# A change to a kernel

A Trainium2 kernel in raw Bass. Each change is traced through the code before it is run; then its result is given, and at the end why.

## The inputs

From the reference program:

~~~python
D_MODEL = 1024
BATCH = 1
SEQ = 256
DEPTH = 2
DEC_BATCH = 8
DEC_SEQ = 4
PAST_LEN = 2048
PAGE_SIZE = 128
RET_HEADS = 4
RET_DK = 64
RET_DV = 128
ML_HEADS = 4
ML_DH = 128
CONV_W = 4
RW_HEADS = 8
RW_DH = 64
RW_LORA_W = 64
RW_LORA_A = 64
RW_LORA_G = 128
RET_W = RET_HEADS * RET_DV
ML_W = ML_HEADS * ML_DH
RW_W = RW_HEADS * RW_DH
BRANCH_W = RET_W
N_BRANCH = 3
RW_COLS = 3 * RW_W + RW_LORA_W + RW_LORA_A + RW_LORA_G
IN_SPLITS = (RET_HEADS * RET_DK, RET_HEADS * RET_DK, RET_W, RET_W,
             ML_W, ML_W, ML_HEADS, ML_HEADS, ML_W,
             RW_COLS, N_BRANCH * D_MODEL)
RW_SPLITS = (RW_W, RW_W, RW_W, RW_LORA_W, RW_LORA_A, RW_LORA_G)
N_IN = sum(IN_SPLITS)
D_FF = 2816
N_EXPERTS = 8
TOP_K = 2
D_FF_EXPERT = 1408
N_DENSE = (DEPTH + 1) // 2
N_MOE = DEPTH // 2
CHUNK = 128
NORM_EPS = 1e-6
GN_EPS = 1e-5
RW_GN_EPS = 64e-5
ROPE_BASE = 10000.0
RW_DECAY_SCALE = 0.606531
kernel_name = 'hybrid_retention_mlstm_rwkv7_moe_step'
~~~

The reference program's inputs, by name, type and shape:

~~~text
x_prompt: float32 [1, 256, 1024]
x_sample: float32 [8, 4, 1024]
state_ret: float32 [2, 8, 4, 64, 128]
state_mlstm_C: float32 [2, 8, 4, 128, 128]
state_mlstm_n: float32 [2, 8, 4, 128]
state_mlstm_m: float32 [2, 8, 4]
state_mlstm_conv: float32 [2, 8, 3, 512]
state_rwkv: float32 [2, 8, 8, 64, 64]
state_rwkv_shift: float32 [2, 8, 1792]
norm_mix: float32 [2, 1024]
w_in: float32 [2, 1024, 7944]
ret_gn: float32 [2, 512]
ml_conv_w: float32 [2, 4, 512]
ml_conv_b: float32 [2, 512]
ml_wq: float32 [2, 4, 128, 128]
ml_wk: float32 [2, 4, 128, 128]
ml_bi: float32 [2, 4]
ml_bf: float32 [2, 4]
ml_gn: float32 [2, 512]
ml_skip: float32 [2, 512]
rw_mu: float32 [2, 1792]
rw_w0: float32 [2, 512]
rw_w2: float32 [2, 64, 512]
rw_a0: float32 [2, 512]
rw_a2: float32 [2, 64, 512]
rw_g2: float32 [2, 128, 512]
rw_kk: float32 [2, 512]
rw_ka: float32 [2, 512]
rw_rk: float32 [2, 512]
rw_gn_w: float32 [2, 512]
rw_gn_b: float32 [2, 512]
w_branch: float32 [2, 3, 512, 1024]
w_out: float32 [2, 1024, 1024]
norm_ffn: float32 [2, 1024]
ffn_w_gate: float32 [1, 1024, 2816]
ffn_w_up: float32 [1, 1024, 2816]
ffn_w_down: float32 [1, 2816, 1024]
moe_router: float32 [1, 1024, 8]
moe_w_gate: float32 [1, 8, 1024, 1408]
moe_w_up: float32 [1, 8, 1024, 1408]
moe_w_down: float32 [1, 8, 1408, 1024]
final_norm: float32 [1024]
~~~

## The kernel

This version passes the check below. Parts that the changes do not touch are left out, as marked.

~~~python
from contextlib import ExitStack
import concourse.bass as bass
import numpy as np
from concourse import mybir
F32 = mybir.dt.float32
ACT = mybir.ActivationFunctionType
ALU = mybir.AluOpType
AX_X = mybir.AxisListType.X
P = 128
DEPTH = 2
D = 1024
KT = D // P
TP, SB, ST = 256, 8, 4
TS = SB * ST
T = TP + TS
# ... lines 16 to 24 left out
NE = 8
NDENSE = 2
MB = 128
MAXB = -(-T // MB)
MAXEXTRA = (2 * T - 1) // MB
# ... lines 30 to 38 left out
NORM_EPS, GN_EPS, RW_GN_EPS = 1e-6, 1e-5, 64e-5
# ... lines 40 to 58 left out
for _n, _w in (("ident", 128), ("ones", 128), ("swap", 128), ("cent128", 128), ("cent64", 128), ("ones64", 128),
# ... lines 60 to 66 left out
def shape_constants():
# ... lines 68 to 73 left out
    put("ones", np.ones((P, P)))
# ... lines 75 to 97 left out
    for name, ok in (("p", np.ones((CH, CH), bool)), ("s", blk)):
# ... lines 99 to 126 left out
PLAN_N = 2 * (NE + MAXEXTRA + 1) + 1
# ... lines 128 to 162 left out
    def __init__(self, sem, per_layer=1):
        self.sem, self.per = sem, per_layer
# ... lines 165 to 168 left out
        self.sem, self.whole, self.offset = whole.sem, whole, offset
# ... lines 170 to 190 left out
    def after(self, passes, turns, padded=0):
# ... lines 192 to 199 left out
PLACES = [("norm", 24), ("shift", 24), ("lora", 10), ("square", 12), ("bonus", 24), ("pre", 12), ("gram", 6), ("first", 24)]
# ... lines 201 to 222 left out
def build(nc, a, o):
    with ExitStack() as ctx:
        def sb(name, shape):
            return ctx.enter_context(nc.sbuf_tensor(name, shape, F32))
        def sig(name, per_layer=1):
            return Signal(ctx.enter_context(nc.semaphore(name)), per_layer)
        ps = ctx.enter_context(nc.psum_tensor("ps", [P, 8, 512], F32))
        X = sb("X", [P, KT, T])
        xn = sb("xn", [P, KT, T])
# ... lines 232 to 238 left out
        rstd = sb("rstd", [P, T])
# ... lines 240 to 261 left out
        def C(name, w, rows=P, off=0):
            return con[0:rows, CON[name] + off:CON[name] + off + w]
        def V(l, name, j=0):
            return vec[:, l, VEC[name] + j:VEC[name] + j + 1]
        norm_sq = at(4158, KT, T)
# ... lines 267 to 334 left out
        xt = at(7000, 3, D)
# ... lines 336 to 340 left out
        yg = at(13560, D)
        comb, posb = at(14600, NE, T), at(16904, NE, T)
        pcon = at(19208, NPC)
        lg, top, gt, eq, cum, ex, posn = (at(20100 + 24 * k, 3, NE) for k in range(7))
        cnt, cnt2 = at(20270, 3), at(20274, 3)
        crow, prow = at(20300, T), at(20600, T)
        slots_n = (MAXB - 1) * NE
        need, rank = at(20900, slots_n), at(20916, slots_n)
        hits, hits2 = at(20940, MAXEXTRA, slots_n), at(21020, MAXEXTRA, slots_n)
        draft = at(21100, PLAN_N)
        plan = ctx.enter_context(nc.sbuf_tensor("plan", [1, PLAN_N], mybir.dt.int32))
        def PCON(name, w, rows=P, off=0):
            return pcon[0:rows, PC[name] + off:PC[name] + off + w]
        slot_ld = [sig(f"slot_loaded{s}") for s in range(RING)]
        slot_fr = [sig(f"slab_used{s}") for s in range(RING)]
        ld_con, ld_x, ld_lw, ld_hist = sig("ld_con"), sig("ld_x"), sig("ld_lw"), sig("ld_hist")
# ... lines 357 to 363 stand in the diff
        gate_v, gate_s = sig("gate_rows_vector", 2), sig("gate_rows_scalar", 3)
        u_abs, lf_ok = Part(gate_v, 0), Part(gate_v, 1)
        u_exp, gr_ok, er_ok = Part(gate_s, 0), Part(gate_s, 1), Part(gate_s, 2)
        ml_col, ml_colv = sig("ml_col"), sig("ml_colv")
        mqk_p, mqk_e, kdec_ok = sig("mqk_p", 11), sig("mqk_e", 11), sig("kdec_ok")
        ml_bc, ml_wl, ml_ex, ml_pw = sig("ml_bc", 4), sig("ml_wl", 4), sig("ml_ex", 4), sig("ml_pw", 4)
        ml_s = sig("ml_scores", 4)
        ml_nd, ml_ad, ml_h = sig("ml_nd", 4), sig("ml_ad", 4), sig("ml_h", 4)
        ml_cp, ml_cpe, ml_kb, ml_sc, ml_sca = sig("ml_cp"), sig("ml_cpe"), sig("ml_kb", 8), sig("ml_sc", 8), sig("ml_sca", 8)
        ml_out, co_ok, so_ok = sig("ml_out"), sig("conv_out_ok"), sig("shift_out_ok")
        hn_c, hn_s, hn_x, hn_v = sig("hn_c", 12), sig("hn_s", 12), sig("hn_x", 12), sig("hn_v", 12)
        hn_r, hn_q, hn_y = sig("hn_r", 3), sig("hn_q", 3), sig("hn_y", 3)
        r_sw, r_qr, r_kt, r_ktd = sig("r_sw", 4), sig("r_qr"), sig("r_kt", 3), sig("r_ktd", 3)
        r_sc, r_pw, r_o, r_oe = sig("r_sc", 4), sig("r_pw", 4), sig("r_o", 4), sig("r_oe", 4)
# ... lines 378 to 395 left out
        f_out, x_mix = sig("f_out", 4), sig("x_mix", 8)
        g_done, s_done, h_done = sig("g_done"), sig("s_done"), sig("h_done")
        y_done = sig("y_done")
# ... lines 399 to 406 left out
        sc_p, sc_e = sig("scatter_p"), sig("scatter_e")
        ETURNS, EPAD = FT + DSL, -(FT + DSL) % RING
        CREDIT_H, CREDIT_Y = 3, 2
        TOK = ((0, P), (P, P), (TP, TS))
        block = ctx.enter_context(nc.Block())
        @block.sync
        def _(sp):
            turns = Turns()
            def load(turns, src, width):
                s, n = turns.take()
                if not isinstance(n, int) or n > 0:
                    sp.wait_ge(slot_fr[s].sem, n)
                sp.dma_start(ring[:, s, 0:width], src).then_inc(slot_ld[s].sem, 16)
            sp.dma_start(X[:, :, :], a["x"]).then_inc(ld_x.sem, 16)
            sp.dma_start(con[:, :], a["con"]).then_inc(ld_con.sem, 16)
            sp.dma_start(vec[:, :, :], a["vec"]).then_inc(ld_con.sem, 16)
            sp.dma_start(gate_bias[:, :, :], a["bias"]).then_inc(ld_con.sem, 16)
            sp.dma_start(m0[:, :, :], a["m0"]).then_inc(ld_con.sem, 16)
# ... lines 425 to 431 stand in the diff
                with sp.Fori(0, len(UNITS) // 4) as j:
                    inner = turns.loop(j, 4)
                    for k in range(4):
                        slab = a["mix"][l, bass.ds(j * 4 + (len(EARLY) + k), 1), :, 0:12 * P]
                        load(inner, slab.rearrange("a p n -> p (a n)"), 12 * P)
                turns.after(len(UNITS) // 4, 4)
                for k in range(4):
                    load(turns, a["mix"][l, len(EARLY) + len(UNITS) + k], SLOT)
                if l == 0:
                    with sp.Fori(0, NDENSE) as e:
                        inner = turns.loop(e, FT + KT, 1)
                        for f in range(FT):
                            load(inner, a["gu"][bass.ds(e * FT + f, 1)].rearrange("a p n -> p (a n)"), SLOT)
                        for d in range(KT):
                            load(inner, a["down"][bass.ds(e * KT + d, 1)].rearrange("a p n -> p (a n)"), FT * P)
                    turns.after(NDENSE, FT + KT, 1)
                    continue
                def expert(i, e):
                    inner = turns.loop(i, ETURNS, EPAD)
                    for f in range(FT):
                        load(inner, a["egu"][bass.ds(e * FT + f, 1)].rearrange("a p n -> p (a n)"), SLOT)
                    for k in range(DSL):
                        width = D * len(DOWN[k])
                        load(inner, a["edown"][bass.ds(e * DSL + k, 1), :, 0:width].rearrange("a p n -> p (a n)"), width)
                sp.wait_ge(*rw_y(l))
                sp.dma_start(pcon, a["pcon"]).then_inc(ld_con.sem, 16)
                expert(0, 0)
                sp.wait_ge(*plan_ok(0))
# ... lines 460 to 466 stand in the diff
        def _(pe):
            turns = Turns()
            mm = pe.matmul
            def slab(turns):
                s, n = turns.take()
# ... lines 472 to 482 stand in the diff
                    kind, j = GROUPS[n]
                    if n >= 4:
                        pe.wait_ge(*evac(l, n - 3))
                    bank = ps[:, n % 4, :]
                    if kind in ("mi", "mf"):
                        if kind == "mi":
                            pe.wait_ge(ld_lw.sem, 16 * (l + 1))
                        off = LW["if"] + (4 if kind == "mf" else 0)
                        for k in range(KT):
                            last = mm(bank[0:NH, 0:T], lw[:, off + 8 * k:off + 8 * k + 4], xn[:, k, :],
                                      start=(k == 0), stop=(k == KT - 1))
                        last.then_inc(proj.sem, 1)
                        continue
                    tokens = kind in ("mv", "rv")
                    piece, part, is_last = piece_of(kind, j)
                    if current[0] != (l, kind, piece):
                        current[0], current[1] = (l, kind, piece), slab(turns)
                    s = current[1]
                    for k in range(KT):
                        if tokens:
                            c0, m = TOK[part]
# ... lines 504 to 509 stand in the diff
                    if is_last:
                        last.then_inc(slot_fr[s].sem, 1)
                    else:
                        last.then_inc(proj.sem, 1)
            def head_norm(q, src, sq, centre, ones):
                for j in range(4):
                    last = mm(ps[:, 4 + j, 0:T], centre, src[:, j, :], start=True, stop=True)
                    last.then_inc(hn_c.sem, 1)
                for j in range(4):
                    pe.wait_ge(hn_s.sem, 4 * q + j + 1)
                    pe.wait_ge(hn_x.sem, 4 * q + j + 1)
                    mm(ps[:, 4 + j, 0:T], ones, sq[:, j, :], start=True, stop=True).then_inc(hn_v.sem, 1)
            def mlstm_columns(l):
                pe.wait_ge(*gr_ok(l))
                for i, (c0, m) in enumerate(TOK):
                    for r in range(2):
                        last = pe.transpose(ps[0:m, 4, 8 * i + 4 * r:8 * i + 4 * r + 4],
                                            (rows[0:NH, 0, c0:c0 + m], rows[0:NH, 3, c0:c0 + m])[r],
                                            C("ident", NH, NH))
# ... lines 529 to 543 left out
            def mlstm_head(l, h):
# ... lines 545 to 561 left out
                for bank, part in ((7, "num"), (4, "den")):
                    def left(i):
                        rows_ = TOK[i][1]
                        return mvt[0:rows_, i, P * h:P * h + P] if part == "num" else C("ones", P, rows_)
# ... lines 566 to 575 left out
                    else:
                        mm(ps[:, bank, TP:T], C("ones", P), nq, start=False, stop=True,
                           skip_group_check=True).then_inc(ml_nd.sem, 1)
            def mlstm_state(l):
# ... lines 580 to 585 left out
                for h in range(NH):
                    for i in range(2):
                        last = mm(ps[:, 5, h:h + 1], mkt[:, i, P * h:P * h + P], C("ones", 1),
                                  start=(i == 0), stop=(i == 1))
                last.then_inc(ml_cp.sem, 1)
                for b in range(SB):
# ... lines 592 to 594 left out
                    for h in range(NH):
                        mm(ps[:, 6 + b % 2, P * h:P * h + P], kb[0:TS, b % 2, P * h:P * h + P],
                           mvt[0:TS, 2, P * h:P * h + P], start=True, stop=True)
                        last = mm(ps[:, 5, 8 + NH * b + h:9 + NH * b + h], kb[0:TS, b % 2, P * h:P * h + P],
                                  C("ones", 1, TS), start=True, stop=True)
# ... lines 600 to 602 left out
            def retention_rotate(l):
                pe.wait_ge(*evac(l, through("rk")))
                for j in range(4):
                    mm(ps[:, 4 + j, 0:T], C("swap", P), rqk[:, j, :], start=True, stop=True).then_inc(r_sw.sem, 1)
            def retention_keys(l):
                pe.wait_ge(*r_qr(l))
                for i, (c0, m) in enumerate(TOK):
                    for j in range(2):
                        last = pe.transpose(ps[0:m, 4 + i, P * j:P * j + P], qr[:, 2 + j, c0:c0 + m], C("ident", P))
# ... lines 612 to 663 left out
            def rwkv_prepare(l):
# ... lines 665 to 678 left out
                for j in range(4):
                    mm(ps[:, 4 + j, 0:T], C("ones64", P), rw_e1[:, j, :], start=True, stop=True)\
# ... lines 681 to 683 left out
                for j in range(4):
                    mm(ps[:, 4 + j, 0:T], C("ones64", P), rw_e2[:, j, :], start=True, stop=True)\
                        .then_inc(w_bo.sem, 1)
                fill(l, 24)
                for c in range(NC):
                    w = CH if c < NC - 1 else TS
                    for j in range(4):
                        last = pe.transpose(ps[0:w, 2 + c % 2, P * j:P * j + P], zs[:, 8 + j, CH * c:CH * c + w],
                                            C("ident", P))
# ... lines 693 to 722 left out
            def rwkv_invert(l):
# ... lines 724 to 726 left out
                for m in range(len(LEVELS)):
# ... lines 728 to 744 left out
                    if m < len(LEVELS) - 1:
                        for q in range(5):
# ... lines 747 to 749 left out
                            for k in range(4):
                                u = 4 * q + k
                                last = pe.transpose(ps[0:CH, 2 + q, P * k:P * k + P], Xc[:, u, :],
                                                    C("ident", P))
                            last.then_inc(w_t.sem, 1)
                        fill(l, 2)
            def rwkv_tokens(l):
                fill(l, 1)
                pe.wait_ge(*w_pe(l, 15))
                for c in range(NC):
                    for j in range(NP4):
                        last = pe.transpose(ps[:, 2 + c, P * j:P * j + P], BK[:, j, c, :], C("ident", P))
# ... lines 762 to 774 left out
            def rwkv_chunk(l, c):
# ... lines 776 to 794 left out
                if sample:
                    pe.wait_ge(*w_cxe(l))
                    for j in range(NP4):
                        last = pe.transpose(ps[0:TS, 7, P * j:P * j + P], CX[:, j, 0, :], C("ident", P))
# ... lines 799 to 840 left out
            def unit_gate(l, s, bank, k0, k1):
                for k in range(k0, k1):
                    last = mm(ps[:, bank, 0:T], ring[:, s, P * k:P * k + P], xn[:, k, :], start=(k == 0),
# ... lines 844 to 872 left out
            def closing(l):
# ... lines 874 to 885 left out
                        pe.wait_ge(u_mul.sem, i * 4 + (base + k - 1))
                        unit_branch(s[k], 4 + k % 2, y_rw)
                turns.after(2, 4)
                pe.wait_ge(*u_add(l, 24))
                for d in range(KT):
                    if d % 2 == 0:
                        s = slab(turns)
                    if d >= 2:
                        pe.wait_ge(*x_mix(l, d - 1))
                    for k in range(KT):
                        w0 = 256 * k + P * (d % 2)
                        last = mm(ps[:, 6 + d % 2, 0:T], ring[:, s, w0:w0 + P], mixed[:, k, :],
                                  start=(k == 0), stop=(k == KT - 1))
                    last.then_inc((slot_fr[s] if d % 2 else f_out).sem, 1)
# ... lines 900 to 905 stand in the diff
                last.then_inc(rt_lg.sem, 1)
                for n in range(6):
                    c0, m = TOK[n // 2]
                    for k in range(4):
                        last = pe.transpose(ps[0:m, n, P * k:P * k + P], xn[:, 4 * (n % 2) + k, c0:c0 + m], C("ident", P))
                    last.then_inc(xt_p.sem, 1)
                pe.wait_ge(ld_con.sem, 80)
                pe.wait_ge(*rt_sel(0))
                for i, (c0, m) in enumerate(TOK):
                    for k in range(i + 1):
                        mask = PCON("tri", m, TOK[k][1]) if k == i else C("ones", m, TOK[k][1])
                        mm(ps[0:m, 7, NE * i:NE * i + NE], mask, gt[0:TOK[k][1], k, :], start=(k == 0), stop=(k == i))
                for k, (c0, m) in enumerate(TOK):
                    last = mm(ps[0:1, 7, 32:32 + NE], C("ones", 1, m), gt[0:m, k, :], start=(k == 0), stop=(k == 2))
                last.then_inc(rt_pos.sem, 1)
                pe.wait_ge(*rt_cb(0))
                for bank, src in ((6, ex), (7, posn)):
                    for i, (c0, m) in enumerate(TOK):
                        last = pe.transpose(ps[0:NE, bank, c0:c0 + m], src[0:m, i, :], C("ident", m, m))
# ... lines 925 to 943 left out
            def scatter(n):
# ... lines 945 to 947 left out
                for d in range(KT):
                    if d >= 2:
                        pe.wait_ge(sc_e.sem, n * KT + (d - 1))
                    mm(ps[:, 4 + d % 2, 0:T], yg[:, P * d:P * d + P], pick_out, start=True, stop=True)\
                        .then_inc(sc_p.sem, 1)
            def experts():
                base = FT * NDENSE + CREDIT_H
                pe.wait_ge(xt_a.sem, 3)
                pe.wait_ge(xt_d.sem, 3)
                gather(0)
                broadcast_rows()
                pe.wait_ge(*plan_ok(0))
                npass = pe.value_load(plan[0:1, PLAN_N - 1:PLAN_N], min_val=NE, max_val=NE + MAXEXTRA)
                with pe.Fori(0, npass) as i:
                    inner = turns.loop(i, ETURNS, EPAD)
                    pe.wait_ge(ga_a.sem, i + 1)
                    pe.wait_ge(ga_d.sem, i + 1)
                    for f in range(FT):
                        if f == 3:
                            scatter(i)
                        s = slab(inner)
                        pe.wait_ge(h_done.sem, i * FT + (base + max(f - 1, 0)))
                        for w in range(2):
                            for k in range(KT):
                                w0 = P * (KT * w + k)
                                last = mm(ps[:, 2 * (f % 2) + w, 0:MB], ring[:, s, w0:w0 + P], xg[:, k, :],
                                          start=(k == 0), stop=(k == KT - 1))
                            last.then_inc((slot_fr[s] if w else g_done).sem, 1)
                    pe.wait_ge(sc_e.sem, i * KT + KT)
                    gather(i + 1)
                    for tiles in DOWN:
                        s = slab(inner)
                        for n, f in enumerate(tiles):
                            pe.wait_ge(h_done.sem, i * FT + (base + f + 1))
                            for w in range(2):
                                w0 = D * n + 512 * w
                                last = mm(ps[:, 6 + w, :], ehid[:, f, :], ring[:, s, w0:w0 + 512],
                                          start=(f == 0), stop=(f == FT - 1))
                                if f == FT - 1 and w == 0:
                                    last.then_inc(do_p.sem, 1)
                        last.then_inc(slot_fr[s].sem, 1)
                pe.wait_ge(ga_a.sem, npass + 1)
                pe.wait_ge(ga_d.sem, npass + 1)
                scatter(npass)
            def feed_forward():
                with pe.Fori(0, NDENSE) as e:
                    inner = turns.loop(e, FT + KT, 1)
                    for f in range(FT):
                        s = slab(inner)
# ... lines 997 to 1002 stand in the diff
                            last.then_inc((slot_fr[s] if w else g_done).sem, 1)
                    for d in range(KT):
                        s = slab(inner)
                        pe.wait_ge(y_done.sem, e * KT + (d + 1))
                        for f in range(FT):
                            if d == 0:
                                pe.wait_ge(h_done.sem, e * FT + (CREDIT_H + f + 1))
                            last = mm(ps[:, 6 + d % 2, 0:T], ring[:, s, P * f:P * f + P], hid[:, f, :],
                                      start=(f == 0), stop=(f == FT - 1))
                        last.then_inc(slot_fr[s].sem, 1)
                turns.after(NDENSE, FT + KT, 1)
            pe.wait_ge(ld_con.sem, 64)
            for l in range(DEPTH):
                norm(2 * l)
# ... lines 1017 to 1026 left out
                head_norm(3 * l, ml_o, ml_sq, C("cent128", P), C("ones", P))
# ... lines 1028 to 1041 left out
                head_norm(3 * l + 1, ret_o, ret_sq, C("cent128", P), C("ones", P))
# ... lines 1043 to 1052 left out
                head_norm(3 * l + 2, rw_o, rw_sq, C("cent64", P), C("ones64", P))
                closing(l)
                norm(2 * l + 1)
                if l == 0:
                    feed_forward()
                else:
                    route()
                    experts()
            norm(2 * DEPTH)
        @block.scalar
        def _(act):
            turns = Turns()
            A = act.activation
            links = [0]
            def link(ins):
# ... lines 1068 to 1082 stand in the diff
            def projections(l, first, end):
                for n in range(first, end):
                    kind, j = GROUPS[n]
                    piece, part, is_last = piece_of(kind, j)
                    if piece is not None and current[0] != (l, kind, piece):
                        current[0] = (l, kind, piece)
                        current[1:] = turns.take()
                    if is_last:
                        act.wait_ge(slot_fr[current[1]].sem, current[2] + 1)
                    else:
                        act.wait_ge(*proj(l, sum(not piece_of(*g)[2] for g in GROUPS[:n + 1])))
                    src = ps[:, n % 4, 0:T]
                    if kind == "mx":
                        A(mxp[:, j, XPAD:XPAD + TP], src[:, 0:TP], ACT.Copy)
                        dst = mxp[:, j, XPAD + TP:].rearrange("p (b t) -> p b t", b=SB)[:, :, XPAD:]
                        last = A(dst, seq4(src[:, TP:T]), ACT.Copy)
                    elif kind == "zrw":
# ... lines 1100 to 1102 left out
                    elif kind in ("mi", "mf"):
                        w = 0 if kind == "mi" else 1
                        last = A(rows[0:NH, w, :], src[0:NH, :], ACT.Identity, bias=gate_bias[:, l, w:w + 1])
                    elif kind in ("mv", "rv"):
# ... lines 1107 to 1109 left out
                    elif kind in ("rq", "rk"):
                        last = A(rqk[:, j + (2 if kind == "rk" else 0), :], src, ACT.Copy,
                                 scale=1.0 if kind == "rq" else DK ** -0.5)
                    elif kind == "mo":
# ... lines 1114 to 1117 left out
            def head_norm(q, src, sq):
                for j in range(4):
                    act.wait_ge(hn_x.sem, 4 * q + j + 1)
                    A(sq[:, j, :], src[:, j, :], ACT.Square).then_inc(hn_s.sem, 1)
                if q % 3 == 1:
                    unit_gates(q // 3, "norm", 0, 1)
                act.wait_ge(*hn_r(0, q + 1))
                A(sq, sq, ACT.Sqrt).then_inc(hn_q.sem, 1)
                if q % 3 == 1:
                    unit_gates(q // 3, "norm", 1)
# ... lines 1128 to 1168 left out
            def rwkv_prepare(l):
# ... lines 1170 to 1174 left out
                for n in range(12):
# ... lines 1176 to 1180 left out
                    else:
                        last = A((rw_lw, rw_a)[which][:, j, :], src, ACT.Sigmoid,
                                 bias=V(l, ("w0", "a0")[which], j))
# ... lines 1184 to 1252 left out
            def feed_forward():
                with act.Fori(0, NDENSE) as e:
# ... lines 1255 to 1257 left out
                turns.after(NDENSE, FT + KT, 1)
# ... lines 1259 to 1261 left out
            def experts():
                act.wait_ge(*rt_e(0))
                A(ex, ex, ACT.Exp).then_inc(rt_ex.sem, 1)
                for n in (0, 2, 4):
                    act.wait_ge(xt_p.sem, n + 1)
                    m = TOK[n // 2][1]
                    A(xt[0:m, n // 2, 0:512], ps[0:m, n, :], ACT.Copy).then_inc(xt_a.sem, 1)
                gathered(0)
                for e in range(NE):
                    act.wait_ge(rt_bc.sem, 2 * e + 1)
                    A(comb[:, e, :], ps[:, e % 2, 0:T], ACT.Copy).then_inc(rt_cbe.sem, 1)
                act.wait_ge(*plan_ok(0))
                npass = act.value_load(plan[0:1, PLAN_N - 1:PLAN_N], min_val=NE, max_val=NE + MAXEXTRA)
                with act.Fori(0, npass) as i:
                    for f in range(FT):
                        act.wait_ge(g_done.sem, i * FT + (FT * NDENSE + f + 1))
                        A(esil[:, f % 3, :], ps[:, 2 * (f % 2), 0:MB], ACT.Silu).then_inc(s_done.sem, 1)
# ... lines 1279 to 1285 stand in the diff
                projections(l, 0, AT_CONV)
                act.wait_ge(*conv_acc(l))
                A(xc, xc, ACT.Silu).then_inc(xc_ok.sem, 1)
                projections(l, AT_CONV, AT_GATES)
                mlstm_gates(l)
                projections(l, AT_KEYS, AT_HEADS)
                mlstm_qk(l)
                for h in range(NH):
                    mlstm_head(l, h)
                    projections(l, AT_HEADS + 3 * h + 2, AT_HEADS + 3 * h + 3)
                mlstm_state(l)
                projections(l, AT_STATE, AT_MLNORM)
                head_norm(3 * l, ml_o, ml_sq)
                projections(l, AT_MLNORM, AT_RET)
                retention(l)
                projections(l, AT_RSTATE, NG)
                head_norm(3 * l + 1, ret_o, ret_sq)
                rwkv_prepare(l)
                unit_gates(l, "gram")
                unit_gates(l, "first")
                rwkv_invert(l)
                rwkv_chunks(l)
                head_norm(3 * l + 2, rw_o, rw_sq)
                closing(l)
                norm(2 * l + 1)
# ... lines 1311 to 1318 stand in the diff
            links = [0]
            TT, TSC, STT = dve.tensor_tensor, dve.tensor_scalar, dve.scalar_tensor_tensor
            MUL, ADD, SUB, MAX, MIN = ALU.mult, ALU.add, ALU.subtract, ALU.max, ALU.min
            def link(ins):
                links[0] += 1
                ins.then_inc(dch.sem, 1)
                dve.wait_ge(dch.sem, links[0])
            def mid(ap, n):
                return ap.unsqueeze(1).broadcast_to([ap.shape[0], n, ap.shape[1]])
            def end(ap, n):
                return ap.unsqueeze(len(ap.shape)).broadcast_to(list(ap.shape) + [n])
            def norm(n):
                l = min(n // 2, DEPTH - 1)
                gain = "final" if n == 2 * DEPTH else ("norm_mix", "norm_ffn")[n % 2]
                dve.wait_ge(*nm_ms(n))
                link(TSC(rstd[:, :], ps[:, 4, 0:T], 1.0 / D, NORM_EPS, MUL, ADD))
# ... lines 1335 to 1342 stand in the diff
                    dve.tensor_copy(src[:, j, :], ps[:, 4 + j, 0:T]).then_inc(hn_x.sem, 1)
                for j in range(4):
                    dve.wait_ge(hn_v.sem, 4 * q + j + 1)
                    last = TSC(sq[:, j, :], ps[:, 4 + j, 0:T], 1.0 / n, eps, MUL, ADD)
                link(last)
                dve.reciprocal(sq, sq).then_inc(hn_r.sem, 1)
                if q % 3 == 1:
                    unit_sums(q // 3, "norm", 0, 1)
                dve.wait_ge(*hn_q(0, q + 1))
                finish()
            def histories(l):
                dve.wait_ge(ld_hist.sem, 32 * (l + 1))
                dve.memset(mxp[:, :, 0:XPAD], 0.0)
                dve.memset(z[:, :, 0:1], 0.0)
# ... lines 1357 to 1362 left out
            def conv(l):
                for j in range(4):
                    dve.wait_ge(*evac(l, j + 1))
                    smp = mxp[:, j, XPAD + TP:].rearrange("p (b t) -> p b t", b=SB)
                    for k in range(CONV):
                        w = V(l, "conv_w", 4 * k + j)
                        accp, accs = xc[:, j, 0:TP], seq4(xc[:, j, TP:T])
                        inp, ins = mxp[:, j, k:k + TP], smp[:, :, k:k + ST]
                        if k == 0:
                            TSC(accp, inp, w, V(l, "conv_b", j), MUL, ADD)
                            last = TSC(accs, ins, w, V(l, "conv_b", j), MUL, ADD)
                        else:
                            STT(accp, inp, w, accp, MUL, ADD)
                            last = STT(accs, ins, w, accs, MUL, ADD)
# ... lines 1377 to 1387 left out
            def mlstm_gates(l):
# ... lines 1389 to 1391 left out
                link(TSC(R[2], R[1], -1.0, None, MUL))
                link(TT(R[2], R[2], R[1], MAX))
                TSC(R[1], R[1], 0.0, None, MIN).then_inc(u_abs.sem, 1)
                dve.wait_ge(*u_exp(l))
                link(TT(R[1], R[1], R[2], SUB))
                link(dve.tensor_tensor_scan(R[3], C("reset_mul", T, NH), R[1], 0.0, MUL, ADD))
                link(TT(R[0], R[0], R[3], SUB))
                link(dve.tensor_tensor_scan(cum, C("reset_add", T, NH), R[0], 0.0, ADD, MAX))
                TSC(cum[:, 0:TP], cum[:, 0:TP], 0.0, None, MAX)
                m0b = end(m0[:, l, :], ST)
                link(TT(seq4(cum[:, TP:T]), seq4(cum[:, TP:T]), m0b, MAX))
                TSC(R[1], cum, -1.0, None, MUL)
# ... lines 1404 to 1409 left out
                TSC(R[3][:, 0:TP], R[0][:, 0:TP], cum[:, TP - 1:TP], None, SUB)
# ... lines 1411 to 1422 left out
            def mlstm_head(l, h):
# ... lines 1424 to 1431 left out
                STT(ml_W[:, 0:P], ps[:, 4, 0:P], g[0], C("causal_neg", P), ADD, ADD)
                TSC(ml_W[:, P:TP], ps[:, 4, P:TP], g[0], None, ADD)
                STT(ml_W[:, TP:TP + P], ps[:, 4, P:TP], g[1], C("causal_neg", P), ADD, ADD)
                STT(ml_W[0:TS, TP + P:PW], ps[0:TS, 4, TP:T], g[2][0:TS, :], C("sample_neg", TS, TS), ADD, ADD)\
# ... lines 1436 to 1445 left out
            def mlstm_state(l):
                dve.wait_ge(*ml_cpe(l))
                for b in range(SB):
                    if b >= 2:
                        dve.wait_ge(*ml_sc(l, b - 1))
                    TSC(kb[0:TS, b % 2, :], mkt[0:TS, 2, :], C("bmask", 1, TS, b), None, MUL).then_inc(ml_kb.sem, 1)
# ... lines 1452 to 1461 left out
            def mlstm_finish(l):
                for j in range(4):
                    last = STT(ml_o[:, j, :], ml_o[:, j, :], V(l, "ml_gn", j), ml_sq[:, j, :], MUL, MUL)
                link(last)
                for j in range(4):
                    last = STT(ml_o[:, j, :], xc[:, j, :], V(l, "ml_skip", j), ml_o[:, j, :], MUL, ADD)
# ... lines 1468 to 1470 left out
            def retention(l):
                TT(qr, rqk, mid(C("cos", T), 4), MUL)
                for j in range(4):
                    dve.wait_ge(*r_sw(l, j + 1))
                    last = TT(rt[:, j, :], ps[:, 4 + j, 0:T], C("sin", T), MUL)
                link(last)
                link(TT(qr, qr, rt, ADD))
                for i in range(2):
                    last = TT(qd[:, i, :], qr[:, i, TP:T], C("qdec", TS, P, TS * i), MUL)
                last.then_inc(r_qr.sem, 1)
                for i, (_, m) in enumerate(TOK):
# ... lines 1482 to 1484 left out
                    TT(dst, src, end(C("kdec", NH, m, NH * i), DK), MUL).then_inc(r_ktd.sem, 1)
# ... lines 1486 to 1493 left out
                for b in range(SB):
                    if b >= 2:
                        dve.wait_ge(*r_ss(l, b - 1))
                    TSC(rkb[0:TS, b % 2, :], ktd[0:TS, 2, :], C("bmask", 1, TS, b), None, MUL).then_inc(r_kb.sem, 1)
# ... lines 1498 to 1500 left out
            def retention_update(l, b):
                dve.wait_ge(*r_ss(l, b + 1))
                for i in range(2):
                    last = STT(S0_ret[:, b, i, :], S0_ret[:, b, i, :], C("g4", 1, P, i),
                               ps[:, 5 + b % 2, P * i:P * i + P], MUL, ADD)
                last.then_inc(r_ssa.sem, 1)
            def retention_finish(l):
                for j in range(4):
                    last = STT(ret_o[:, j, :], ret_o[:, j, :], V(l, "ret_gn", j), ret_sq[:, j, :], MUL, MUL)
# ... lines 1510 to 1512 left out
            def rwkv_prepare(l):
# ... lines 1514 to 1519 left out
                unit_sums(l, "norm", 1)
                link(TT(zs[:, :, 0:TP], z[:, :, 0:TP], z[:, :, 1:1 + TP], SUB))
                unit_sums(l, "shift", 0, 1)
                for j in range(ZT):
# ... lines 1524 to 1526 left out
                    last = STT(zs[:, j, 0:TP], zs[:, j, 0:TP], V(l, "mu", j), z[:, j, 1:1 + TP], MUL, ADD)
                link(last)
                for j in range(ZT):
                    d = seq4(zs[:, j, TP:T])
                    last = STT(d, d, V(l, "mu", j), zq[:, j][:, :, 1:], MUL, ADD)
                last.then_inc(w_zs.sem, 1)
                dve.wait_ge(*w_zs(l))
                for j in range(4):
                    last = TSC(rw_kk[:, j, :], zs[:, 4 + j, :], V(l, "kk", j), None, MUL)
# ... lines 1536 to 1540 left out
                for j in range(4):
                    last = TSC(rw_e2[:, j, :], rw_a[:, j, :], -1.0, V(l, "ka", j), ADD, MUL)
                link(last)
                link(STT(rw_kp, rw_e2, 1.0, zs[:, 4:8, :], ADD, MUL))
                for j in range(4):
                    last = STT(rw_e2[:, j, :], zs[:, j, :], V(l, "rk", j), rw_kp[:, j, :], MUL, MUL)
                for j in range(4):
                    dve.wait_ge(*w_ss(l, j + 1))
                    last = TSC(rw_e1[:, j, :], ps[:, 4 + j, 0:T], 1e-24, None, MAX)
# ... lines 1550 to 1560 left out
                link(TSC(rw_lw, rw_lw, -RW_DECAY, None, MUL))
                for j in range(4):
                    last = dve.tensor_tensor_scan(rw_e1[:, j, :], C("reset64", T), rw_lw[:, j, :], 0.0, MUL, ADD)
# ... lines 1564 to 1584 left out
            def rwkv_gram(l):
                for c in range(NC):
                    mask = C("gram_p" if c < NC - 1 else "gram_s", P)
# ... lines 1588 to 1621 left out
            def rwkv_invert(l):
                for m in range(len(LEVELS)):
                    for g in range(3):
# ... lines 1625 to 1628 left out
                        link(TT(Yc[:, us, :], src, mid(C("joins", CH, P, CH * m), n), MUL))
# ... lines 1630 to 1642 left out
            def rwkv_chunks(l):
                for c in range(NC):
                    dve.wait_ge(*w_r(l, c + 1))
                    if c == NC - 1:
                        link(TSC(Rn[0:CH, :], ps[0:CH, 2, :], -1.0, None, MUL))
# ... lines 1648 to 1654 left out
                    TSC(Rn[0:CH, :], ps[0:CH, 2, :], -1.0, None, MUL).then_inc(w_rn.sem, 1)
# ... lines 1656 to 1666 left out
                for b in range(SB):
                    if b >= 2:
                        dve.wait_ge(*w_st(l, b - 1))
                    TSC(KBm[b % 2], BKt[:, NC - 1, :], C("bmask2", 1, P, b), None, MUL).then_inc(w_kb.sem, 1)
# ... lines 1671 to 1681 left out
            def rwkv_finish(l):
                for j in range(4):
                    last = STT(rw_o[:, j, :], rw_o[:, j, :], V(l, "gn_w", j), rw_sq[:, j, :], MUL, MUL)
                link(last)
                for j in range(4):
                    last = STT(rw_o[:, j, :], rw_o[:, j, :], V(l, "gn_b", j), rw_bv[:, j, :], ADD, ADD)
# ... lines 1688 to 1702 left out
            def closing(l):
# ... lines 1704 to 1715 left out
                for d in range(KT):
# ... lines 1717 to 1721 left out
                    TT(X[:, d, :], X[:, d, :], ps[:, 6 + d % 2, 0:T], ADD).then_inc(x_mix.sem, 1)
            def route():
# ... lines 1724 to 1726 left out
                dve.memset(yg[:, 512:D], 0.0).then_inc(yg_d.sem, 1)
# ... lines 1728 to 1742 left out
                link(TSC(cnt, cnt, -1.0, 2.0, MUL, ADD))
# ... lines 1744 to 1753 left out
                STT(posn[:, 0:2, :], ps[:, 7, 0:16].rearrange("p (i e) -> p i e", i=2), 1.0, gt[:, 0:2, :], ADD, MUL)
                STT(posn[0:TS, 2, :], ps[0:TS, 7, 16:24], 1.0, gt[0:TS, 2, :], ADD, MUL)
# ... lines 1756 to 1760 left out
                for n in (1, 3, 5):
                    dve.wait_ge(xt_p.sem, n + 1)
                    m = TOK[n // 2][1]
                    dve.tensor_copy(xt[0:m, n // 2, 512:D], ps[0:m, n, :]).then_inc(xt_d.sem, 1)
# ... lines 1765 to 1781 left out
            def pick_tokens(e, b):
                for i, (c0, m) in enumerate(TOK):
# ... lines 1784 to 1789 left out
                    last = TSC(pick_in[0:m, i, :], places, scalar, None, ALU.is_equal)
# ... lines 1791 to 1794 left out
            def scattered(n):
                for d in range(KT):
                    dve.wait_ge(sc_p.sem, n * KT + (d + 1))
                    TT(X[:, d, :], X[:, d, :], ps[:, 4 + d % 2, 0:T], ADD).then_inc(sc_e.sem, 1)
            def experts():
                gathered(0)
                for e in range(NE):
                    dve.wait_ge(rt_bc.sem, 2 * e + 2)
                    dve.tensor_copy(posb[:, e, :], ps[:, 2 + e % 2, 0:T]).then_inc(rt_pbe.sem, 1)
                dve.wait_ge(rt_pbe.sem, NE)
                dve.wait_ge(rt_cbe.sem, NE)
                blocks = NE + MAXEXTRA + 1
                npass = dve.value_load(plan[0:1, PLAN_N - 1:PLAN_N], min_val=NE, max_val=NE + MAXEXTRA)
                with dve.Fori(0, npass) as i:
                    inner = turns.loop(i, ETURNS, EPAD)
                    e = dve.value_load(plan[0:1, bass.ds(i, 1)], min_val=0, max_val=NE - 1)
                    b = dve.value_load(plan[0:1, bass.ds(i + blocks, 1)], min_val=0, max_val=MAXB - 1)
                    e1 = dve.value_load(plan[0:1, bass.ds(i + 1, 1)], min_val=0, max_val=NE - 1)
                    b1 = dve.value_load(plan[0:1, bass.ds(i + (blocks + 1), 1)], min_val=0, max_val=MAXB - 1)
                    for f in range(FT):
                        if f == 3:
                            scattered(i)
                            STT(pick_out, posb[:, bass.ds(e, 1), :].rearrange("p a n -> p (a n)"),
                                pcon[:, bass.ds(b + PC["iotac"], 1)],
                                comb[:, bass.ds(e, 1), :].rearrange("p a n -> p (a n)"), ALU.is_equal, MUL)\
                                .then_inc(out_ok.sem, 1)
                            pick_tokens(e1, b1)
                        s, used = inner.take()
                        dve.wait_ge(s_done.sem, i * FT + (FT * NDENSE + f + 1))
                        dve.wait_ge(slot_fr[s].sem, used + 1)
                        TT(ehid[:, f, :], ps[:, 2 * (f % 2) + 1, 0:MB], esil[:, f % 3, :], MUL).then_inc(h_done.sem, 1)
                    gathered(i + 1)
                    for k in range(DSL):
                        s, used = inner.take()
                    dve.wait_ge(slot_fr[s].sem, used + 1)
                    dve.tensor_copy(yg[:, 512:D], ps[:, 7, :]).then_inc(yg_d.sem, 1)
                scattered(npass)
            def feed_forward():
                with dve.Fori(0, NDENSE) as e:
# ... lines 1834 to 1839 left out
                    for d in range(KT):
                        s, used = inner.take()
                        dve.wait_ge(slot_fr[s].sem, used + 1)
                        TT(X[:, d, :], X[:, d, :], ps[:, 6 + d % 2, 0:T], ADD).then_inc(y_done.sem, 1)
                turns.after(NDENSE, FT + KT, 1)
            for k in range(3):
                dve.sem_inc(h_done.sem, 1)
            for k in range(2):
                dve.sem_inc(y_done.sem, 1)
            dve.wait_ge(ld_con.sem, 64)
            for l in range(DEPTH):
                turns.pass_over(len(EARLY))
                norm(2 * l)
# ... lines 1853 to 1870 left out
                norm(2 * l + 1)
                if l == 0:
                    feed_forward()
                else:
                    route()
                    experts()
            norm(2 * DEPTH)
        @block.gpsimd
        def _(pool):
            for l in range(DEPTH):
                if l > 0:
                    pool.wait_ge(y_done.sem, CREDIT_Y + KT * NDENSE)
# ... lines 1883 to 1885 left out
                pool.dma_start(C0, a["C"][l]).then_inc(ld_c0.sem, 16)
# ... lines 1887 to 1918 left out
                pool.dma_start(o["rw_p"][l], Sbd).then_inc(st_rw.sem, 16)
                pool.wait_ge(*w_sta(l, 8))
                pool.dma_start(o["rw_s"][l], S0bd).then_inc(st_rw.sem, 16)
            for s, n in ((st_small, 32), (st_ml, 64), (st_ret, 32), (st_rw, 32)):
                pool.wait_ge(s.sem, n * DEPTH)
def kernel(**inputs):
# ... lines 1925 to 1929 left out
    x = _np.concatenate([f["x_prompt"].reshape(TP, D), f["x_sample"].reshape(TS, D)], 0)
# ... lines 1931 to 1940 left out
    router = _np.concatenate([_np.zeros((DEPTH - 1, D, NE), _np.float32), f["moe_router"]], 0)
# ... lines 1942 to 1948 left out
    w_br = f["w_branch"].reshape(DEPTH, 3, 4, P, D)
    w_out = rows_of(f["w_out"])
    for n, (kind, j) in enumerate(EARLY + UNITS + OUTS):
        if kind == "unit":
            c0 = 4872 + j[0] * D + j[1] * P
# ... lines 1954 to 1956 left out
        elif kind == "out":
# ... lines 1958 to 1965 left out
    arrays["down"] = half(f["ffn_w_down"], 0).reshape(NDENSE, FT, P, KT, P).transpose(0, 3, 2, 1, 4)\
        .reshape(NDENSE * KT, P, FT * P)
    arrays["egu"] = _np.concatenate([cut(f["moe_w_gate"][0]), cut(f["moe_w_up"][0])], 2)
    down = f["moe_w_down"][0].reshape(NE, FT, P, D)
    ed = _np.zeros((NE, DSL, P, 2, D), _np.float32)
    for k, tiles in enumerate(DOWN):
        ed[:, k, :, 0:len(tiles)] = down[:, tiles].transpose(0, 2, 1, 3)
    arrays["edown"] = ed.reshape(NE * DSL, P, 2 * D)
# ... lines 1974 to 1977 left out
    arrays["C"] = f["state_mlstm_C"].transpose(0, 3, 1, 2, 4)
# ... lines 1979 to 1997 left out
    y = r["y"].transpose(2, 1, 0).reshape(T, D)
# ... lines 1999 to 2013 left out
    out = (y[:TP].reshape(1, TP, D), y[TP:].reshape(SB, ST, D), ret_p, C_p, n_p, m_p, conv_p, rw_p, shift[:, 0:1],
           ret_s, C_s, n_s, m_s, conv_s, rw_s, shift[:, 1:])
    return tuple(_np.ascontiguousarray(v) for v in out)
~~~

## The check

Each version is built for the chip and then run in the instruction-level simulator with its race detector on. The run must end, and the outputs must be finite and agree with the reference within bounds. A version can fail by a data race, a semaphore race, a deadlock, NaN or inf, wrong values, a read of memory that it has not written, or a refusal by the build. The simulator fills memory that was never written with NaN and refuses most reads of bytes that still belong to an earlier tile. The race detector takes semaphore waits and drains, with what follows from them, as order. Queue order serves between TensorE's matmuls and transposes, except in the row-tile case below; on another engine it does not order a compute instruction's write after an earlier compute instruction's read, whatever the distance. It also counts as data races, when nothing orders them, two engines on one PSUM bank and 32-partition quadrant, reads included; two matmuls from different row tiles of one tiling mode into one bank and quadrant; and two Pool instructions in which different Q7 cores both read or both write the same 16 partitions, the cores being counted from each operand's start partition. A wait on an engine's compute instruction covers its earlier compute instructions. Most reads of SBUF or PSUM bytes last written under another tensor's name are refused, padding included.

## Change 1, to the kernel above

~~~diff
--- before.py
+++ after.py
@@ -357,7 +357,7 @@
         ld_c0, ld_n0, ld_ret, ld_rw = sig("ld_c0"), sig("ld_n0"), sig("ld_ret"), sig("ld_rw")
         st_ml, st_small, st_ret, st_rw, st_y = sig("st_ml"), sig("st_small"), sig("st_ret"), sig("st_rw"), sig("st_y")
         dch, ach, gch = sig("vector_chain"), sig("scalar_chain"), sig("pool_chain")
-        nm_sq, nm_ms, nm_rec, nm_rstd, nm_xn = (sig(n) for n in ("nm_sq", "nm_ms", "nm_rec", "nm_rstd", "nm_xn"))
+        nm_sq, nm_ms, nm_rec, nm_rstd, nm_xn = sig("nm_sq", 8), sig("nm_ms"), sig("nm_rec"), sig("nm_rstd"), sig("nm_xn", 8)
         proj, evac = sig("proj", NPROJ), sig("evac", NG)
         pads = sig("pads")
         conv_acc, xc_ok = sig("conv_acc"), sig("xc_ok")
@@ -425,7 +425,7 @@
             for l in range(DEPTH):
                 if l > 0:
                     sp.wait_ge(*x_mix(l - 1, 8))
-                    sp.wait_ge(*nm_xn(2 * l - 1))
+                    sp.wait_ge(*nm_xn(2 * l - 1, KT))
                 sp.dma_start(lw[:, :], a["lw"][l]).then_inc(ld_lw.sem, 16)
                 for k in range(len(EARLY)):
                     load(turns, a["mix"][l, k], SLOT)
@@ -460,7 +460,7 @@
                 npass = sp.value_load(plan[0:1, PLAN_N - 1:PLAN_N], min_val=NE, max_val=NE + MAXEXTRA)
                 with sp.Fori(1, npass) as i:
                     expert(i, sp.value_load(plan[0:1, bass.ds(i, 1)], min_val=0, max_val=NE - 1))
-            sp.wait_ge(*nm_xn(2 * DEPTH))
+            sp.wait_ge(*nm_xn(2 * DEPTH, KT))
             sp.dma_start(o["y"], xn[:, :, :]).then_inc(st_y.sem, 16)
             sp.wait_ge(st_y.sem, 16)
         @block.tensor
@@ -472,11 +472,10 @@
                 pe.wait_ge(slot_ld[s].sem, (n + 1) * 16)
                 return s
             def norm(n):
-                pe.wait_ge(*nm_sq(n))
                 for k in range(KT):
+                    pe.wait_ge(*nm_sq(n, k + 1))
                     last = mm(ps[:, 4, 0:T], C("ones", P), norm_sq[:, k, :], start=(k == 0), stop=(k == KT - 1))
                 last.then_inc(nm_ms.sem, 1)
-                pe.wait_ge(*nm_xn(n))
             current = [None, None]
             def groups(l, first, end):
                 for n in range(first, end):
@@ -504,6 +503,8 @@
                             last = mm(bank[0:m, 0:256], xn[:, k, c0:c0 + m], ring[:, s, 256 * k:256 * k + 256],
                                       start=(k == 0), stop=(k == KT - 1))
                         else:
+                            if n == 0:
+                                pe.wait_ge(*nm_xn(2 * l, k + 1))
                             w0 = 256 * k + P * part
                             last = mm(bank[:, 0:T], ring[:, s, w0:w0 + P], xn[:, k, :],
                                       start=(k == 0), stop=(k == KT - 1))
@@ -900,6 +901,7 @@
             def route():
                 for i, (c0, m) in enumerate(TOK):
                     for k in range(KT):
+                        pe.wait_ge(*nm_xn(3, k + 1))
                         last = mm(ps[0:m, 6, NE * i:NE * i + NE], xn[:, k, c0:c0 + m],
                                   lw[:, LW["router"] + NE * k:LW["router"] + NE * k + NE],
                                   start=(k == 0), stop=(k == KT - 1))
@@ -997,6 +999,8 @@
                         pe.wait_ge(h_done.sem, e * FT + (f + (2 if f < 2 else 1)))
                         for w in range(2):
                             for k in range(KT):
+                                if f == 0 and w == 0:
+                                    pe.wait_ge(*nm_xn(1, k + 1))
                                 w0 = P * (KT * w + k)
                                 last = mm(ps[:, 2 * (f % 3) + w, 0:T], ring[:, s, w0:w0 + P], xn[:, k, :],
                                           start=(k == 0), stop=(k == KT - 1))
@@ -1068,15 +1072,19 @@
                 links[0] += 1
                 ins.then_inc(ach.sem, 1)
                 act.wait_ge(ach.sem, links[0])
-            def norm(n):
+            def norm(n, npass=None):
+                if n % 2 == 1:
+                    act.wait_ge(st_rw.sem, 32 * (n // 2 + 1))
                 if n == 0:
                     act.wait_ge(ld_x.sem, 16)
-                elif n % 2 == 1:
-                    act.wait_ge(*x_mix(n // 2, 8))
-                    act.wait_ge(st_rw.sem, 32 * (n // 2 + 1))
-                elif n == 2:
-                    act.wait_ge(y_done.sem, CREDIT_Y + KT * NDENSE)
-                A(norm_sq, X[:, :, :], ACT.Square).then_inc(nm_sq.sem, 1)
+                for k in range(KT):
+                    if n % 2 == 1:
+                        act.wait_ge(*x_mix(n // 2, k + 1))
+                    elif n == 2:
+                        act.wait_ge(y_done.sem, CREDIT_Y + KT * (NDENSE - 1) + k + 1)
+                    elif n > 2:
+                        act.wait_ge(sc_e.sem, npass * KT + (k + 1))
+                    A(norm_sq[:, k, :], X[:, k, :], ACT.Square).then_inc(nm_sq.sem, 1)
                 act.wait_ge(*nm_rec(n))
                 A(rstd[:, :], rstd[:, :], ACT.Sqrt).then_inc(nm_rstd.sem, 1)
             current = [None, 0, 0]
@@ -1279,7 +1287,7 @@
                     gathered(i + 1)
                     act.wait_ge(do_p.sem, i + 1)
                     A(yg[:, 0:512], ps[:, 6, :], ACT.Copy).then_inc(yg_a.sem, 1)
-                act.wait_ge(sc_e.sem, npass * KT + KT)
+                return npass
             act.wait_ge(ld_con.sem, 64)
             for l in range(DEPTH):
                 norm(2 * l)
@@ -1311,8 +1319,8 @@
                 if l == 0:
                     feed_forward()
                 else:
-                    experts()
-            norm(2 * DEPTH)
+                    npass = experts()
+            norm(2 * DEPTH, npass)
         @block.vector
         def _(dve):
             turns = Turns()
@@ -1335,8 +1343,7 @@
                 dve.reciprocal(rstd[:, :], rstd[:, :]).then_inc(nm_rec.sem, 1)
                 dve.wait_ge(*nm_rstd(n))
                 for k in range(KT):
-                    last = STT(xn[:, k, :], X[:, k, :], V(l, gain, k), rstd[:, :], MUL, MUL)
-                last.then_inc(nm_xn.sem, 1)
+                    STT(xn[:, k, :], X[:, k, :], V(l, gain, k), rstd[:, :], MUL, MUL).then_inc(nm_xn.sem, 1)
             def head_norm(q, src, sq, n, eps, finish):
                 for j in range(4):
                     dve.wait_ge(hn_c.sem, 4 * q + j + 1)
~~~

### Trace

**Step 1. The diff, hunk by hunk.**
- Signals: `nm_sq` and `nm_xn` now count 8 per norm.
- SP, layer prologue: the wait becomes `nm_xn(2 * l - 1, KT)`.
- SP, end: the wait becomes `nm_xn(2 * DEPTH, KT)` before the `y` store from `xn`.
- PE `norm`: one `nm_sq(n, k + 1)` wait before each matmul into `ps[:, 4, 0:T]`; the closing `nm_xn(n)` wait is gone.
- PE `groups`: in group 0, a wait `nm_xn(2 * l, k + 1)` before each matmul.
- PE `route`: a wait `nm_xn(3, k + 1)` before each router matmul into bank 6.
- PE `feed_forward`: a wait `nm_xn(1, k + 1)` at `f == 0 and w == 0`.
- ACT `norm`: eight squares into `norm_sq[:, k, :]`, for n > 0 each behind its own `x_mix`, `y_done` or `sc_e` count; the `st_rw` wait moves to the front.
- ACT `experts`: the wait `sc_e >= npass * KT + KT` is replaced by `return npass`.
- ACT tail: `npass` is passed to `norm(2 * DEPTH, npass)`.
- DVE `norm`: each `STT` into `xn[:, k, :]` increments `nm_xn`.

**Step 2. Counts of the two widened signals.** Do increments and waits agree? ACT gives 8 `nm_sq` per norm and DVE 8 `nm_xn`. For n = 0, PE waits for `nm_sq` 1 to 8; for n = 1, 9 to 16; for n = 4, 33 to 40. SP at l = 1 waits for `nm_xn(1, 8)` = 16, and at the end for 5 × 8 = 40. These are exactly the totals after norms 1 and 4. Each semaphore has one incrementing engine, so no count can be met by a stranger.

**Step 3. The removed PE wait on `nm_xn(n)`.** Which reads of `xn` relied on it?
- Mixing layers: `conv` waits for `evac(l, j + 1)` and reads `mxp[:, j]`, so groups 0 to 3 are the `mx` kind. They take the `else` branch, where the new waits stand. By k = 7 the count 8(2l) + 8 has been seen, so groups 1 onward are covered on the same queue.
- `feed_forward`: e = 0, f = 0, w = 0 sees counts 9 to 16. w = 1 and later f follow. For e = 1 the waits are already met.
- `route`: for i = 0, k = 0..7 sees 25 to 32, before the transposes of `xn`.
- After norm 4 PE has no work.

Every printed reader is guarded. Lines 1017 to 1026 are not shown, so nothing is claimed about them.

**Step 4. The mean-square bank after the removal.** Can PE overwrite bank 4 before DVE's `TSC(rstd[:, :], ps[:, 4, 0:T], ...)`? The first `nm_xn` increment of a norm comes from an `STT` behind that `TSC` and behind `nm_rstd`. PE's next matmul after norms 0, 1, 2 and 3 waits for at least that increment, so the read is covered.

**Step 5. ACT's partial waits on X.** Is `X[:, k]` final when squared?
- n = 1 and 3: `x_mix(n // 2, k + 1)` is incremented by the add for d = k.
- n = 2: two credits, then eight adds for e = 0, then k + 1 of e = 1, giving 2 + 8 + k + 1, which matches `CREDIT_Y + KT * (NDENSE - 1) + k + 1`. For k = 7 this is 18.
- n = 4: `scattered(npass)` brings `sc_e` to `npass * KT + (d + 1)`, matching d = k.

The data in X is right in each case. `elif n > 2` is reached only by n = 4, where `npass` is given.

**Step 6. Early writes of `norm_sq`.** The buffer is at word 4158 and is 8 × 288 = 2304 words, ending at 6462. At norm 4 the final scatter reads `yg` (13560) and `pick_out`; `xt` starts at 7000, `comb` at 14600 and `posb` at 16904. The visible ones lie clear. The addresses of `mixed`, `hid` and `pick_out` are left out, so their overlap with squares issued during the last output or down matmuls cannot be settled here. The `st_rw` wait still precedes all squares at odd n.

**Step 7. Early writes of bank 4 by PE.** The first matmul of a norm now needs only the first square. Which reader of bank 4 may still be pending?
- n = 1 and 3: `closing` writes `ps[:, 6 + d % 2, 0:T]` and DVE reads 6 and 7. The earlier units in banks 4 and 5 finished before `u_add(l, 24)`. No meeting on bank 4.
- n = 2: the down part uses `ps[:, 6 + d % 2, 0:T]`. The last f to use bank 4 is f = 8, read by ACT's Silu, an earlier ACT instruction than the square. That is ordered.
- n = 4: PE runs `scatter(npass)` first, which writes `ps[:, 4 + d % 2, 0:T]`. This is the norm's own bank for even d.

**Step 8. Norm 4 by hand.** Let B = `npass * KT`. In `scatter`, d = 6 waits for `sc_e >= B + 5` and writes bank 4. d = 7 waits for `sc_e >= B + 6` and writes bank 5. DVE's add for d = 6,
`TT(X[:, d, :], X[:, d, :], ps[:, 4 + d % 2, 0:T], ADD).then_inc(sc_e.sem, 1)`,
reads bank 4 and brings `sc_e` to B + 7. PE has therefore observed at most B + 6.

PE then enters `norm(4)`. It waits for `nm_sq(4, 1)` = 33 and issues `mm(ps[:, 4, 0:T], ..., start=True)`. ACT gives the 33rd increment after `sc_e >= B + 1`. The chain thus carries DVE's d = 0 add, and PE's own waits carry d up to 5. Neither carries the d = 6 add.

Does another wait stand between? `scatter(npass)` is the last line of PE's `experts`, and `norm` has only the `nm_sq` wait before its matmul. ACT's former `sc_e >= npass * KT + KT` was the closing edge and is removed. Matmuls k = 1 to 5 need `sc_e` B + 2 to B + 6, also short of B + 7. Only k = 6 gains the edge, through the seventh square.

PE's write of bank 4 at k = 0 is thus unordered with DVE's read of bank 4 for d = 6. It is a write after read on the same bytes, and also two engines in one bank and quadrant. The Trainium skill's page "PSUM — Partial Sum Buffer" says the hardware does not arbitrate such a meeting but raises an error, so the two accesses need an order between them, here a semaphore wait. None does.

**Step 9. The remaining places.** `rstd` at norm 4 is written by DVE after `nm_ms(4)`, which follows the eighth square and so all adds. The `y` store waits for 40. No cycle of waits appears: each square depends on DVE adds, the `st_rw` stores or the load of X, and none of these depends on the norm. The operands have legal forms: SBUF squares, and fp32 matmuls into PSUM.

**Step 10. Weighing.** The counts close and X is ready where it is squared. The open edge is in the final norm: bank 4 is shared by the last scatter's d = 6 and the mean-square sum. The missing order does not depend on timing. If timing is unlucky, X tile 6 would also be wrong, but the missing order should be reported first. Forecast: the race detector stops the version on PSUM bank 4, PE against DVE.

Verdict before the run: it fails with a data race (chance of passing: 5 in 100).

### Result

The version failed with a data race.

~~~text
PsumBankConflict: PSUM bank conflict (core 0): DVE READ(ps) and the earlier PE WRITE(ps) both use PSUM bank 4, partitions 0-31, and nothing orders them: the earlier instruction is PE instruction #5876 and engine DVE is only synchronized with PE instructions through #5870.
Prior Instruction I-5812 :  PE Matmult wait:S[nm_sq]>=37 out=[dt.float32@ps_set+2048:[[4096, 128], [1, 288]]] in=[dt.float32@arena_set+5310:[[26900, 128], [1, 288]], dt.float32@con_set+128:[[4382, 128], [1, 128]]] start_tensor_calc=False stop_tensor_calc=False tile_size=(128, 128) tile_position=(0, 0) 
Current Instruction I-9294 : DVE TensorTensor wait:S[scatter_p]>=R[DVE_tmp_9291] out=[dt.float32@X_set+1728:[[2304, 128], [1, 288]]] in=[dt.float32@X_set+1728:[[2304, 128], [1, 288]], dt.float32@ps_set+2048:[[4096, 128], [1, 288]]] op=AluOpType.add  update:S[scatter_e]++1
~~~

## Trying a fix

Step 8 found this. `nm_sq` 37 is matmul k = 4 of norm 4 into bank 4; X offset 1728 = 6 × 288 is the d = 6 add. DVE is synchronized with PE only through #5870, before #5876. PE needs `scatter_e` at `npass * KT + 7` before that norm.

~~~diff
--- before.py
+++ after.py
@@ -992,4 +992,5 @@
                 pe.wait_ge(ga_d.sem, npass + 1)
                 scatter(npass)
+                pe.wait_ge(sc_e.sem, npass * KT + (KT - 1))
             def feed_forward():
                 with pe.Fori(0, NDENSE) as e:
~~~

Count 7 of the last scatter is given by the d = 6 add, so bank 4 has been read before the norm's first matmul. The add needs only a scatter matmul that PE has already issued, so no cycle arises. The d = 7 add reads bank 5, and its square still carries its own count. Likely remaining risk: squares 5 to 7 overlapping a buffer with a left-out address, such as `pick_out`, which the stop hid. Chance of passing: 90 in 100.

The patched version passed the check.

The pass confirms that PE lacked one wait before the final norm; the patched version was not run on a chip. The patch cures the fault. Counts up to `npass * KT + (KT - 1)` are what bank 4 needs. It gives up the overlap of that norm's matmuls k = 0 to 5 with the last scatter's d = 6 add; they may still run beside the d = 7 add, which reads bank 5. The other norms keep theirs. Another place is the bank of `ps[:, 4, 0:T]`, moved in both `norm` functions; the last readers of the new bank would have to be checked in the same way. The overlap named in the forecast was a guess at left-out lines; the pass shows no race there.

## Why change 1 failed

The rule comes from the message and the Trainium skill's PSUM page: a semaphore must separate two engines on one bank and quadrant. Before the change, the single square followed `act.wait_ge(sc_e.sem, npass * KT + KT)`, and PE waited for that square. A chip could be harmed too if the timing is unlucky: a collision error with wrong data, or an overwritten d = 6 result (not run).

The trace in hindsight. The forecast was right, by the real cause, and Step 8 decided it. Step 8 stressed k = 0 and the message prints k = 4, which is inside the same range of k = 0 to 5. The result settles the doubt about bank 4 at norm 4. Step 6 left the overlap of `norm_sq` with `mixed`, `hid` and `pick_out` open on left-out lines; the patched version keeps those early squares, so the checker finds no race there. Step 7 rested partly on left-out lines for the unit readers of bank 4 and for the Silu in `feed_forward`.

To carry over. When one wait for a whole buffer is split into a wait per tile, check what else the old wait ordered: here, whether the first early matmul writes a PSUM bank whose last read by another engine only the full count had covered.
